# A change to a kernel

A Trainium2 kernel in raw Bass. Each change is traced through the code before it is run; then its result is given, and at the end why.

## The inputs

From the reference program:

~~~python
D_MODEL = 1024
BATCH = 1
SEQ = 256
DEPTH = 1
HEAD_DIM = 64
ATTN_GROUPS = ((128, 1), (512, 4), (2048, 16))
N_GROUPS = len(ATTN_GROUPS)
ATTN_HEADS_PER_GROUP = 4
ATTN_GROUP_WIDTH = ATTN_HEADS_PER_GROUP * HEAD_DIM
Q_BLOCK = 128
ROPE_THETA = 10000.0
RWKV_HEADS = 8
RWKV_WIDTH = RWKV_HEADS * HEAD_DIM
DECAY_LORA = 32
ICLR_LORA = 32
GATE_LORA = 96
RWKV_GN_EPS = 64e-5
D_FF = 4 * D_MODEL
PLE_DIM = 256
NORM_EPS = 1e-6
ATTN_QKV_COLS = 3 * N_GROUPS * ATTN_GROUP_WIDTH
RWKV_SPLITS = (RWKV_WIDTH, 2 * RWKV_WIDTH, 3 * RWKV_WIDTH,
               3 * RWKV_WIDTH + DECAY_LORA, 3 * RWKV_WIDTH + DECAY_LORA + ICLR_LORA)
RWKV_COLS = 3 * RWKV_WIDTH + DECAY_LORA + ICLR_LORA + GATE_LORA
GATE_COLS = 2 * D_MODEL
IN_COLS = ATTN_QKV_COLS + RWKV_COLS + GATE_COLS
SB_HEADS = 4
DSA_HEADS = 4
NSA_HEADS = 4
BRANCH_WIDTH = 4 * HEAD_DIM
IDX_HEADS = 4
IDX_DIM = 64
DSA_TOPK = 256
CMP_LEN = 32
CMP_STRIDE = 16
CMP_HIDDEN = 128
SEL_LEN = 64
SEL_TOPN = 16
WINDOW = 512
def setup_inputs(seed=0):
    out = dict(first_inputs(seed))
    for name, value in second_inputs(seed + 1).items():
        if name != "x":
            out[name + "_2"] = value
    return out
def setup_inputs(seed=0):
    import zlib
    import numpy as np
    out = dict(_drawn_inputs(seed))
    spreads = {}
    factors = {'rwkv_k_k': 6.16,
     'rwkv_k_a': 3.393,
     'rwkv_ln_w': 3.925,
     'rwkv_ln_b': 4.059,
     'mix_post_norm': 3.843,
     'ffn_pre_norm': 4.05,
     'ffn_post_norm': 4.598,
     'ple_post_norm': 4.829,
     'norm_mix_2': 3.307,
     'cmp_pos_k_2': 8.0,
     'cmp_w1_k_2': 3.588,
     'cmp_w2_k_2': 3.198,
     'cmp_pos_v_2': 6.583,
     'norm_mem_q_2': 8.0,
     'norm_mem_kv_2': 8.0,
     'norm_ffn_2': 2.813}
    for name, (base, spread) in spreads.items():
        noise = np.random.default_rng([zlib.crc32(name.encode()), seed]).standard_normal(out[name].shape)
        drawn = base * np.exp(spread * noise) if base else spread * noise
        out[name] = __import__('jax').numpy.asarray(drawn.astype(out[name].dtype))
    for name, factor in factors.items():
        out[name] = (out[name] * factor).astype(out[name].dtype)
    return out
~~~

## The kernel

This version passes the check below. Parts that the changes do not touch are left out, as marked.

~~~python
from contextlib import ExitStack
import itertools
import math
import numpy as np
import concourse.bass as bass
from concourse import mybir
F32 = mybir.dt.float32
F32R = mybir.dt.float32r
ALU = mybir.AluOpType
ACT = mybir.ActivationFunctionType
AX = mybir.AxisListType.X
NEG = -1e30
# ... lines 13 to 44 left out
    same = r // 64 == s // 64
# ... lines 46 to 94 left out
    def up(self, *name, by=1):
        self.n += by
        assert self.value.setdefault(name, self.n) == self.n, (self.handle, name)
        return self.handle
    def land(self, *name):
        return self.up(*name, by=16)
    def at(self, *name):
        assert self.value[name] if Count.known else True, name
        return self, self.value.get(name, 0)
# ... lines 104 to 107 left out
    def wait_ge(self, count, value):
        if self.past.get(count, 0) < value:
            self.past[count] = value
            self.e.wait_ge(count.handle, value)
class Blank:
    def then_inc(self, sem, by=1):
        return self
    def wait_ge(self, sem, value):
        return self
# ... lines 117 to 139 left out
        more = self.go("side", side)
# ... lines 141 to 148 left out
        sides, k, more = list(sides), 0, True
# ... lines 150 to 164 left out
def rep(ap, n):
    return ap.unsqueeze(1).broadcast_to([ap.shape[0], n, ap.shape[1]])
def halves(bank):
    return bank.rearrange("p (a b) -> p a b", a=2)
# ... lines 169 to 178 left out
def program(nc, A, consts, vecs, pt, out):
    with ExitStack() as ctx:
# ... lines 181 to 185 left out
        PSUM = ctx.enter_context(nc.psum_tensor("psum", [128, 8, 512], F32))
# ... lines 187 to 285 left out
        half_rows = [slice(0, 64), slice(64, 128)]
# ... lines 287 to 291 left out
        QA = view3(P + 20736, 4, 256)
        vt = view3(P + 21760, 2, 660)
        memK = view3(P + 25128, 2, 256)
        memV = view3(P + 25640, 2, 256)
        rz2 = [view3(P + 23080 + 1024 * i, 2, 256) for i in range(2)]
        rt2 = [view3(P + 23592 + 1024 * i, 2, 256) for i in range(2)]
        oC = view3(P, 6, 256)
        Z, SPL, TM = view(P + 26152, 1536), view(P + 27688, 1536), view(P + 29224, 1536)
        z4, s4 = [x.rearrange("p (h t) -> p h t", h=4) for x in (Z, SPL)]
# ... lines 301 to 323 left out
        oM = view3(P + 18432, 2, 256)
# ... lines 325 to 393 left out
        main_pe, main_act, main_dve, main_pool = [count("main_" + n) for n in ("pe", "act", "dve", "pool")]
# ... lines 395 to 400 left out
        stick_pe, stick_act, stick_dve = [count("stick_" + n) for n in ("pe", "act", "dve")]
        dsa_pe, dsa_act, dsa_dve = [[count(f"dsa{i}_" + n) for i in range(2)] for n in ("pe", "act", "dve")]
        cmp_pe, cmp_act, cmp_dve, cmp_pool = [count("cmp_" + n) for n in ("pe", "act", "dve", "pool")]
        nsa_pe, nsa_act, nsa_dve = [[count(f"nsa{i}_" + n) for i in range(2)] for n in ("pe", "act", "dve")]
        mem_pe, mem_act, mem_dve = [count("mem_" + n) for n in ("pe", "act", "dve")]
# ... lines 406 to 498 left out
        def tensor_program(e, turns):
# ... lines 500 to 502 left out
            def bank(b):
                for event in free[b]:
                    q.wait_ge(*event)
                return PSUM[:, b, :]
# ... lines 507 to 705 left out
            def rwkv():
# ... lines 707 to 750 left out
                for i in range(2):
                    def chain(p):
                        half = half_rows[p]
# ... lines 754 to 812 left out
                    q.wait_ge(*rw_act.at("vt", 1))
# ... lines 814 to 868 left out
            def attention():
                for i in range(2):
                    for hh in range(2):
                        W = 128 * (i + 1)
                        nb = 3 * (i + 1)
                        for par in range(2):
                            half = half_rows[par]
# ... lines 876 to 887 left out
                        for par in range(2):
                            q.wait_ge(*at_dve.at("e", i, hh, par))
                            for b0 in range(0, nb, 4):
# ... lines 891 to 895 left out
                                t.then_inc(at_pe.up("t", i, hh, par, b0), 1)
                                free[b] = [at_act.at("t", i, hh, par, b0)]
                            yield
                        for par in range(2):
                            half = half_rows[par]
# ... lines 901 to 903 left out
                            q.wait_ge(*main_act.at("v", 1, 1))
# ... lines 905 to 913 left out
            def up(tag, key, K, l, wait, freed):
                for i in range(2):
                    for n in range(2):
                        b = next(pg)
                        p = bank(b)
                        wait(i)
                        for k in range(K):
                            q.wait_ge(*landed(*key(k // 2)))
                            t = mm(p, l[:, k, 128 * i:128 * i + 128],
                                   slot(held(*key(k // 2)))[:, 1024 * (k % 2) + 512 * n:1024 * (k % 2) + 512 * n + 512], k == 0, k == K - 1)
                        t.then_inc(up_pe.up(tag, i, n), 1)
                        free[b] = freed(i, n)
                        yield
# ... lines 927 to 931 left out
            def gates_up():
                for r in range(4):
                    yield from token_range(st1, 14 + 2 * r, 2, 512, lambda i, r=r: [main_act.at("g1", r, i)], nothing)
# ... lines 935 to 973 left out
            def read2(n):
                return [main_act.at("qa", n) if n < 2 else rope_act.at("in2", n)]
            turns.beside(head("in2", (0, 1, 2, 3), read2, lambda n: rotate2(n - 1)), seam("in2", 1), 5)
            def main_b():
                for n in range(4, 8):
                    yield from feature_chunk(st2, n - 4, next(pg), plan_2[n][1], read2(n), lambda n=n: rotate2(n - 1))
                yield from token_range(st2, 4, 2, 464, lambda i: [main_act.at("vt2", i), main_dve.at("vt2", i)], lambda: rotate2(7))
            turns.alone(main_b())
            pa2 = itertools.cycle((2, 3, 4))
            def gates_main():
# ... lines 984 to 1001 stand in the diff
                    b0 = next(pa2)
                    p = bank(b0)
                    q.wait_ge(*stick_dve.at("sp"))
                    for g in range(2):
# ... lines 1006 to 1008 left out
                    t.then_inc(stick_pe.up("c", hp, 0), 1)
                    free[b0] = [stick_dve.at("w", hp, 0)]
                    b1 = next(pa2)
                    p = bank(b1)
                    for g in range(2):
                        t = mm(p[:, 128 * g:128 * g + 128], LI, s4[:, 2 * hp + g, 256:384], True, True)
                    t.then_inc(stick_pe.up("c", hp, 1), 1)
# ... lines 1016 to 1046 stand in the diff
                for j in range(W // 128):
                    b = next(pool)
                    p = bank(b)
                    q.wait_ge(*event)
                    for h in range(4):
                        t = tr(p[:, 128 * h:128 * h + 128], E[:, h, 128 * j:128 * j + 128])
                    t.then_inc(done.up(name, j), 1)
                    free[b] = [freed(j)]
            def dsa(i):
# ... lines 1056 to 1061 left out
                scores(dsa_pe[i], "s", i, 0, 6, W, lambda par: dsa_dve[i].at("s", 2 + par))
                yield
                turn4(dsa_pe[i], "t", E, W, dsa_dve[i].at("e"), pa2, lambda j: dsa_act[i].at("t", j))
                yield
                b = next(pa2)
                p = bank(b)
                q.wait_ge(*main_dve.at("vt2", 1))
                q.wait_ge(*dsa_act[i].at("t", i))
                for j in range(i + 1):
                    t = mm(p, vt[:, j, 256:384], eT[:, 512 * j:512 * j + 512], j == 0, j == i)
                t.then_inc(dsa_pe[i].up("o"), 1)
                free[b] = [dsa_dve[i].at("o", 1)]
                yield
            def nsa_keys():
# ... lines 1076 to 1078 left out
                for s in range(2):
                    q.wait_ge(*w1_in[s].at(1))
                    for h in range(2):
                        half = half_rows[h]
                        for l in range(16):
                            t = mm(p[h][0:15, 0:128], blk[half, 16 * s + l, :], w1_sb[half, l, :], s == 0 and l == 0, s == 1 and l == 15)
# ... lines 1085 to 1101 left out
            def nsa(i):
# ... lines 1103 to 1111 left out
                for par in range(2):
                    half = half_rows[par]
# ... lines 1114 to 1120 left out
                q.wait_ge(*nsa_dve[i].at("ec"))
# ... lines 1122 to 1129 left out
                for br in (1, 2):
                    scores(nsa_pe[i], ("s", br), i, 4, 7 + br, W, lambda par: nsa_dve[i].at(("s", br), 2 + par))
                    yield
                    turn4(nsa_pe[i], ("t", br), E, W, nsa_dve[i].at(("e", br)), pa2, lambda j: nsa_act[i].at(("t", br), j))
                    yield
                    q.wait_ge(*main_dve.at("vt2", 1))
                    q.wait_ge(*nsa_act[i].at(("t", br), i))
                    for j in range(i + 1):
                        t = mm(po, vt[:, j, 256 + 128 * br:384 + 128 * br], eT[:, 512 * j:512 * j + 512], False, br == 2 and j == i)
                    t.then_inc(nsa_pe[i].up(("o", br)), 1)
                    yield
                free[ob] = [nsa_dve[i].at("o", 1)]
            turns.drive(gates_main(), nsa_keys(), dsa(1), dsa(0), stick())
            def up2(b):
# ... lines 1144 to 1146 left out
                return up(b, lambda k: ("up2", b), 2, oC[:, 2 * b:2 * b + 2, :], wait,
# ... lines 1148 to 1164 left out
            def product(name, b, rhs, events, freed):
# ... lines 1166 to 1177 left out
                t.then_inc(mem_pe.up(name), 1)
                free[b] = freed
                yield
            turns.beside(product("k", 0, memT, [seam_dve.at("mk", i, b) for i in range(2) for b in range(2)], [mem_act.at("k")]),
                         seam("mq", 1), 5)
            turns.alone(product("q", 1, uT, [seam_dve.at("mq", i, b) for i in range(2) for b in range(2)], [mem_act.at("q")]))
            pm = [itertools.cycle((2, 3, 4)), itertools.cycle((5, 6, 7))]
            def mem_side(i):
                E, eT = mem_E[i], mem_eT[i]
                banks = [next(pm[i]) for _ in range(2)]
# ... lines 1188 to 1198 stand in the diff
                    b = next(pm[i])
                    p = bank(b)
                    q.wait_ge(*mem_dve.at("e", i))
                    for h in range(4):
                        t = tr(p[:, 128 * h:128 * h + 128], E[:, h, 128 * j:128 * j + 128])
                    t.then_inc(mem_pe.up("t", i, j), 1)
# ... lines 1205 to 1222 stand in the diff
                turns.go("mem", s)
            p = [bank(0), bank(1)]
            q.wait_ge(*landed("mem_v"))
            w3 = slot3(held("mem_v"), 8, 256)
# ... lines 1227 to 1229 left out
            t.then_inc(mem_pe.up("v"), 1)
            free[0], free[1] = [mem_act.at("v", 0)], [mem_act.at("v", 1)]
            turns.drive(*sides)
            def mem_out(i, banks):
# ... lines 1234 to 1241 stand in the diff
                    yield
                t.then_inc(mem_pe.up("y", i), 1)
                for n in range(2):
                    free[banks[n]] = [seam_dve.at("fn", i, "add", n)]
# ... lines 1246 to 1250 left out
        def scalar_program(e, turns):
            q = Waits(e)
            pa, pg = itertools.cycle((2, 3, 4)), itertools.cycle((0, 1))
            def bank(b):
                return PSUM[:, b, :]
# ... lines 1256 to 1259 left out
            def copy(o, a):
                return e.activation(o, a, ACT.Copy)
# ... lines 1262 to 1266 left out
            def turn_parts(tag, i):
                for b in range(2):
                    n = 5 + (2 * i + b) % 3
                    q.wait_ge(*wo_pe.at(tag, "t", i, b))
                    copy(WO[tag][2][:, 4 * b:4 * b + 4, 128 * i:128 * i + 128], quarters(bank(n))).then_inc(wo_act.up(tag, "th", i, b), 1)
                    yield
            def split(st, j):
# ... lines 1274 to 1280 left out
                for h in range(2):
                    r = slice(nk // 2 * h, nk // 2 * (h + 1))
                    copy(hi[:, r, 0:w], whole[:, r, 0:w]).then_inc(split_act.up(st.tag, j, h), 1)
            def split_u(st, i):
# ... lines 1285 to 1287 left out
                copy(st.uh[:, :, a], uT[:, :, a]).then_inc(split_act.up(st.tag, "u", i), 1)
# ... lines 1289 to 1323 left out
            def split_wo(tag, n, *events):
# ... lines 1325 to 1328 left out
                for h in range(2):
                    c = slice(1024 * h, 1024 * h + 1024)
                    copy(hi[:, c], whole[:, c]).then_inc(wo_act.up(tag, "hi", n, h), 1)
            def split_down(tag, k, hid_at, last):
# ... lines 1333 to 1335 left out
                if k >= K - 8:
                    q.wait_ge(*last)
                elif k >= 3:
                    q.wait_ge(*down_pe.at(tag, 1, k - 3))
                copy(rview(base, 1024), slot(held(tag, k // 2))[:, 1024 * (k % 2):1024 * (k % 2) + 1024]).then_inc(down_act.up(tag, "wh", k), 1)
                q.wait_ge(*hid_at(k))
                copy(rview(base + 1024, 256), hid[:, k, :]).then_inc(down_act.up(tag, "ah", k), 1)
# ... lines 1343 to 1352 left out
            for i in range(2):
                for n in range(2):
                    q.wait_ge(*ple_pe.at(i, n))
                    copy(pE[:, i, 512 * n:512 * n + 512], bank(2 + (2 * i + n) % 3)).then_inc(ple_act.up(i, n), 1)
# ... lines 1357 to 1361 left out
            def z_read(s, b):
# ... lines 1363 to 1366 left out
                for n, (p, j, m) in enumerate(pieces):
                    copy(ZS[s % 2][0:p, j:j + m, 1:257], halves(bank(b))[0:p, j:j + m, :]).then_inc(z_act.up(s, n), 1)
# ... lines 1369 to 1373 left out
            def rope_read(tag, n, m, b, zs):
                if n >= (2 if tag == "qk" else 4):
                    q.wait_ge(*rope_pool.at(tag, n - 2))
                copy(zs, halves(bank(b))[:, 0:m, :]).then_inc(rope_act.up(tag, n), 1)
            def qkv():
# ... lines 1379 to 1381 left out
                def read_v(r, w):
                    return lambda i, p: copy(vtok[:, i, 512 * r:512 * r + w], p[:, 0:w]).then_inc(main_act.up("v", r, i), 1)
# ... lines 1384 to 1386 left out
            def rwkv():
# ... lines 1388 to 1400 left out
                for h in range(2):
                    p = bank(next(rw_bank))
                    q.wait_ge(*rw_pe.at("g", h))
                    copy(G4[:, 512 * h:512 * h + 512], p).then_inc(rw_act.up("g", h), 1)
# ... lines 1405 to 1412 left out
                for i in range(2):
                    p = bank(next(rw_bank))
                    q.wait_ge(*rw_pe.at("vt", i))
                    copy(VT[:, i, :], p).then_inc(rw_act.up("vt", i), 1)
# ... lines 1417 to 1436 left out
                for n in range(2):
# ... lines 1438 to 1440 left out
                    copy(BK[:, n, :], p).then_inc(rw_act.up("bk", n), 1)
                    yield
                for i in range(2):
                    def chain(p):
# ... lines 1445 to 1450 left out
                        for lv in range(6):
# ... lines 1452 to 1455 left out
                            copy(Xt, bank(b)).then_inc(rw_act.up("xt", i, p, lv), 1)
                            if lv < 5:
                                b = next(rw_bank)
                                copy(Xa, bank(b)).then_inc(rw_act.up("xa", i, p, lv), 1)
# ... lines 1460 to 1467 left out
                    copy(Y, p).then_inc(rw_act.up("y", i), 1)
# ... lines 1469 to 1482 left out
            def attention():
                for i in range(2):
                    for hh in range(2):
# ... lines 1486 to 1494 left out
                        for par in range(2):
                            for b0 in range(0, nb, 4):
                                k = min(4, nb - b0)
                                p = bank(next(pa))
                                q.wait_ge(*at_pe.at("t", i, hh, par, b0))
                                copy(at_eT[par][:, 128 * b0:128 * (b0 + k)], p[:, 0:128 * k]).then_inc(at_act.up("t", i, hh, par, b0), 1)
                            yield
                        for par in range(2):
                            half = half_rows[par]
                            p = bank(next(pa))
                            q.wait_ge(*at_pe.at("o", i, hh, par))
                            copy(o_attn[half, hh, 128 * i:128 * i + 128], p[half, 0:128]).then_inc(at_act.up("o", i, hh, par), 1)
# ... lines 1507 to 1512 left out
            def gates_up():
                for r in range(4):
                    def read(i, p):
                        act(gates[:, i, 512 * r:512 * r + 512], p, ACT.Sigmoid).then_inc(main_act.up("g1", r, i), 1)
# ... lines 1517 to 1556 left out
            def relu2(n, b):
                if n >= 2:
                    q.wait_ge(*main_dve.at("ff", n - 2))
                act(rl[n % 2], halves(bank(b)), ACT.Relu).then_inc(main_act.up("ff", n), 1)
            def swiglu(n, b):
                if n >= 2:
                    q.wait_ge(*main_dve.at("fn", n - 2))
                act(sl[n % 2], bank(b)[:, 0:256], ACT.Sigmoid).then_inc(main_act.up("fn", n), 1)
# ... lines 1565 to 1572 left out
            def down_first(tag, hid_at, last):
                for k in range(2, DOWN[tag][2]):
                    split_down(tag, k, hid_at, last)
# ... lines 1576 to 1605 left out
            def read2(n, b):
                if n < 2:
                    copy(QA[:, 2 * n:2 * n + 2, :], halves(bank(b))).then_inc(main_act.up("qa", n), 1)
# ... lines 1609 to 1612 left out
            def read_vt(i, p):
                copy(vt[:, i, 0:256], p[:, 0:256])
                act(g12[:, 12 * i:12 * i + 12], p[:, 448:460], ACT.Sigmoid).then_inc(main_act.up("vt2", i), 1)
# ... lines 1616 to 1621 left out
            pa2 = itertools.cycle((2, 3, 4))
            def gates_main():
                for r in range(6):
                    def read(i, p):
# ... lines 1626 to 1637 stand in the diff
                q.wait_ge(*stick_act.at("exp"))
                act(TM, TM, ACT.Ln, bias=1.0).then_inc(stick_act.up("ln"), 1)
                yield
                for hp in range(2):
                    next(pa2), next(pa2)
                    yield
                for hp in range(2):
                    for n in range(2):
# ... lines 1646 to 1657 stand in the diff
                    act(E[:, h, :], E[:, h, :], ACT.Exp, scale=-1.0, bias=nm[:, h:h + 1], accum=den[:, h:h + 1]) \
                        .then_inc(done_a.up(name[1], h), 1)
            def turn4(done_a, done_p, name, eT, W, pool):
                for j in range(W // 128):
                    p = bank(next(pool))
                    q.wait_ge(*done_p.at(name, j))
                    copy(eT[:, 512 * j:512 * j + 512], p).then_inc(done_a.up(name, j), 1)
            def dsa(i):
# ... lines 1666 to 1668 left out
                banks = [next(pa2) for _ in range(2)]
                for par in range(2):
                    q.wait_ge(*dsa_pe[i].at("rel", par))
                    act(rel[:, par::2, 0:W], halves(bank(banks[par]))[:, :, 0:W], ACT.Relu).then_inc(dsa_act[i].up("rel", par), 1)
# ... lines 1673 to 1675 left out
                next(pa2), next(pa2)
                softmax4(dsa_act[i], dsa_dve[i], ("s", "x"), E, nm, den)
                yield
                turn4(dsa_act[i], dsa_pe[i], "t", eT, W, pa2)
                yield
                next(pa2)
# ... lines 1682 to 1691 left out
            def nsa(i):
# ... lines 1693 to 1695 left out
                next(pa2), next(pa2)
                q.wait_ge(*nsa_dve[i].at("c0"))
                act(EC, EC, ACT.Exp).then_inc(nsa_act[i].up("c"), 1)
                yield
                p = bank(next(pa2))
                q.wait_ge(*nsa_pe[i].at("ct"))
                copy(eTc[0:15, :], p[0:15, :]).then_inc(nsa_act[i].up("ct"), 1)
                yield
                for br in (1, 2):
                    next(pa2), next(pa2)
                    softmax4(nsa_act[i], nsa_dve[i], (("s", br), ("x", br)), E, nm, den)
                    yield
                    turn4(nsa_act[i], nsa_pe[i], ("t", br), eT, W, pa2)
                    yield
                    yield
            turns.drive(gates_main(), nsa_keys(), dsa(1), dsa(0), stick())
# ... lines 1712 to 1718 stand in the diff
            turns.alone(ups[1])
            split_wo("wo2", 2)
            split_wo("wo2", 3, up_dve.at(0, 1, 1))
            for _ in range(3):
# ... lines 1723 to 1740 left out
            def product(name, b, dst):
                for _ in range(3):
                    yield
                q.wait_ge(*mem_pe.at(name))
                copy(dst, halves(bank(b))).then_inc(mem_act.up(name), 1)
# ... lines 1746 to 1748 left out
            pm = [itertools.cycle((2, 3, 4)), itertools.cycle((5, 6, 7))]
            def mem_side(i):
                nm, den, rden = sm_mem[i]
                E, eT = mem_E[i], mem_eT[i]
                next(pm[i]), next(pm[i])
                for h in range(4):
                    q.wait_ge(*mem_dve.at("s", i, h))
                    act(E[:, h, :], E[:, h, :], ACT.Exp, scale=-1.0, bias=nm[:, h:h + 1], accum=den[:, h:h + 1]) \
                        .then_inc(mem_act.up("x", i, h), 1)
                yield
                for j in range(2):
                    p = bank(next(pm[i]))
# ... lines 1761 to 1772 stand in the diff
                turns.go("mem", s)
            q.wait_ge(*mem_pe.at("v"))
            for i in range(2):
                copy(memV[:, i, :], bank(i)[:, 0:256]).then_inc(mem_act.up("v", i), 1)
# ... lines 1777 to 1786 left out
        def vector_program(e, turns):
            q = Waits(e)
            pa, pg = itertools.cycle((2, 3, 4)), itertools.cycle((0, 1))
            def bank(b):
                return PSUM[:, b, :]
# ... lines 1792 to 1794 left out
            def stt(o, a, s, b, op0, op1):
                return e.scalar_tensor_tensor(out=o, in0=a, scalar=s, in1=b, op0=op0, op1=op1)
# ... lines 1797 to 1802 left out
            def post_norm(tag, i, y, h, hsrc):
# ... lines 1804 to 1807 left out
                ts(rs, rs, 1.0 / 1024, EPS, ALU.mult, ALU.add).then_inc(seam_dve.up(tag, i, "pm"), 1)
                q.wait_ge(*seam_pool.at(tag, i, "pr"))
                q.wait_ge(*gain_in[tag].at("gain"))
                for n in range(2):
                    c = slice(512 * n, 512 * n + 512)
                    stt(XN[:, i, c], y[n], rs, gain[tag][:, c], ALU.mult, ALU.mult).then_inc(seam_dve.up(tag, i, "pt", n), 1)
# ... lines 1814 to 1893 left out
            def rotate(tag, n, m, dst, sin):
                q.wait_ge(*rope_pe.at(tag, n))
                tt(dst, halves(bank(5 + n % 3))[:, 0:m, :], rep(sin, m), ALU.mult).then_inc(rope_dve.up(tag, n), 1)
# ... lines 1897 to 2086 left out
            def up(tag, events, read):
                for i in range(2):
                    for n in range(2):
                        p = bank(next(pg))
                        q.wait_ge(*up_pe.at(tag, i, n))
                        for event in events:
                            q.wait_ge(*event)
                        read(i, n, p)
                        yield
# ... lines 2096 to 2143 left out
            def relu2(n, b):
                q.wait_ge(*main_act.at("ff", n))
                tt(hid1[:, 2 * n:2 * n + 2, :], halves(bank(b)), rl[n % 2], ALU.mult).then_inc(main_dve.up("ff", n), 1)
            def swiglu(n, b):
                p, s = bank(b), sl[n % 2]
                q.wait_ge(*main_act.at("fn", n))
# ... lines 2150 to 2194 left out
            def read_vt(i, p):
                q.wait_ge(*main_act.at("vt2", i))
                for d in range(2):
                    e.tensor_copy(vt[:, i, 256:640].rearrange("p (n d v) -> p n d v", n=3, d=2)[:, :, d, :],
                                  p[:, 256:448].rearrange("p (n v) -> p n v", n=3)).then_inc(main_dve.up("vt2", i, d), 1)
                ts(wsc[:, 4 * i:4 * i + 4], p[:, 460:464], 0.0625, None, ALU.mult, None).then_inc(main_dve.up("vt2", i), 1)
# ... lines 2201 to 2205 left out
            turns.alone(main_b())
            pa2 = itertools.cycle((2, 3, 4))
            def gates_main():
                for r in range(6):
# ... lines 2210 to 2223 stand in the diff
                for hp in range(2):
                    hs = slice(2 * hp, 2 * hp + 2)
                    p = bank(next(pa2))
                    q.wait_ge(*stick_pe.at("c", hp, 0))
                    tt(z4[:, hs, 0:256], z4[:, hs, 0:256], halves(p), ALU.subtract).then_inc(stick_dve.up("w", hp, 0), 1)
                    p = bank(next(pa2))
                    q.wait_ge(*stick_pe.at("c", hp, 1))
                    tt(z4[:, hs, 256:384], z4[:, hs, 256:384], p[:, 0:256].rearrange("p (h t) -> p h t", h=2), ALU.subtract) \
# ... lines 2232 to 2240 stand in the diff
                    o = 256 * (h // 2)
                    e.tensor_tensor_reduce(E[:, h, :], banks[h % 2][:, o:o + W], mask, -0.125, 3e38, ALU.add, ALU.min, nm[:, h:h + 1]) \
                        .then_inc(done_d.up(name[0], h), 1)
                q.wait_ge(*done_a.at(name[1], 3))
# ... lines 2245 to 2250 left out
            def spread(done_d, p, br, i):
                for par in range(2):
                    half = half_rows[par]
                    e.tensor_copy(oC[half, 2 * br:2 * br + 2, 128 * i:128 * i + 128], quarters(p)[half, par::2, :]).then_inc(done_d.up("o", par), 1)
            def dsa(i):
# ... lines 2256 to 2259 left out
                done = dsa_dve[i]
                next(pa2), next(pa2)
                for par in range(2):
                    q.wait_ge(*dsa_act[i].at("rel", par))
                for j in range(2):
                    q.wait_ge(*main_dve.at("vt2", j))
                src = msk
                for h in range(4):
                    if h:
                        q.wait_ge(*done.at("acc", h - 1))
                    stt(acc[:, 0:W], rel[:, h, 0:W], wsc[:, 4 * i + h:4 * i + h + 1], src, ALU.mult, ALU.add).then_inc(done.up("acc", h), 1)
                    src = acc[:, 0:W]
                yield
                q.wait_ge(*done.at("acc", 3))
                for r in range(8):
                    if r:
                        q.wait_ge(*done.at("taken", r - 1))
                    e.max(m8, acc[:, 0:W]).then_inc(done.up("max", r), 1)
                    q.wait_ge(*done.at("max", r))
                    e.match_replace(acc[:, 0:W], m8, acc[:, 0:W], TAKEN).then_inc(done.up("taken", r), 1)
                    if r % 2:
                        yield
                q.wait_ge(*done.at("taken", 7))
                ts(add[:, 0:W], acc[:, 0:W], TAKEN, NEG, ALU.is_gt, ALU.mult).then_inc(done.up("add0"), 1)
                q.wait_ge(*done.at("add0"))
                tt(add[:, 0:W], add[:, 0:W], msk, ALU.add).then_inc(done.up("add"), 1)
                q.wait_ge(*done.at("add"))
                banks = [bank(next(pa2)) for _ in range(2)]
                softmax4(dsa_act[i], done, dsa_pe[i], ("s", "x", "e"), E, banks, W, add[:, 0:W], nm, den, rden, None)
                yield
                for j in range(W // 128):
                    next(pa2)
                yield
                p = bank(next(pa2))
# ... lines 2294 to 2319 left out
            def nsa(i):
# ... lines 2321 to 2324 left out
                done = nsa_dve[i]
                gi = g12[:, 12 * i:12 * i + 12].rearrange("p (h b) -> p h b", b=3)
                for par in range(2):
                    p = bank(next(pa2))
                    q.wait_ge(*nsa_pe[i].at("c", par))
                    stt(EC[:, par::2, :], p[:, 0:32].rearrange("p (h n) -> p h n", h=2)[:, :, 0:15], 0.125,
                        rep(const(C_CMA + 15 * i, 15), 2), ALU.mult, ALU.add).then_inc(done.up("c", par), 1)
                q.wait_ge(*done.at("c", 1))
                e.tensor_reduce(mx, EC, AX, ALU.max).then_inc(done.up("cm"), 1)
                q.wait_ge(*done.at("cm"))
                tt(EC, EC, bc(mx, 15), ALU.subtract).then_inc(done.up("c0"), 1)
                q.wait_ge(*nsa_act[i].at("c"))
                tt(EC, EC, rep(const(C_CMM + 15 * i, 15), 4), ALU.mult).then_inc(done.up("c2"), 1)
                q.wait_ge(*done.at("c2"))
                e.tensor_reduce(mx, EC, AX, ALU.add).then_inc(done.up("c3"), 1)
                q.wait_ge(*done.at("c3"))
                ts(mx, mx, 1e-30, None, ALU.max, None).then_inc(done.up("c4"), 1)
                q.wait_ge(*done.at("c4"))
                e.reciprocal(mx, mx).then_inc(done.up("c5"), 1)
                q.wait_ge(*done.at("c5"))
                q.wait_ge(*main_act.at("vt2", i))
                tt(mx, mx, gi[:, :, 0], ALU.mult).then_inc(done.up("c6"), 1)
                q.wait_ge(*done.at("c6"))
                tt(EC, EC, bc(mx, 15), ALU.mult).then_inc(done.up("ec"), 1)
# ... lines 2349 to 2377 left out
            gated2 = [main_act.at("g2", 5, 1)]
# ... lines 2379 to 2411 left out
            pm = [itertools.cycle((2, 3, 4)), itertools.cycle((5, 6, 7))]
            def mem_side(i):
# ... lines 2414 to 2416 left out
                banks = [bank(next(pm[i])) for _ in range(2)]
                for h in range(4):
                    q.wait_ge(*mem_pe.at("s", i, h % 2))
# ... lines 2420 to 2422 left out
                q.wait_ge(*mem_act.at("x", i, 3))
                e.reciprocal(rden, den).then_inc(mem_dve.up("r", i), 1)
                q.wait_ge(*mem_dve.at("r", i))
                tt(E, E, bc(rden, 256), ALU.mult).then_inc(mem_dve.up("e", i), 1)
                yield
# ... lines 2428 to 2435 stand in the diff
                turns.go("mem", s)
            turns.drive(*sides)
            def mem_out():
                for _ in range(2):
                    yield
            turns.alone(mem_out())
            turns.beside(mem_out(), seam_add("fn", 0, mem_pe.at("y", 0), (0, 2), "norm_ffn_2"), 99)
            turns.beside(ff_in("fn", swiglu, "dn2"), seam_add("fn", 1, mem_pe.at("y", 1), (1, 3), "norm_ffn_2"), 5)
            down_first("dn2")
            def final(i, banks):
# ... lines 2446 to 2453 left out
                stt(XN[:, i, :], H[:, i, :], rs, gain["fi"], ALU.mult, ALU.mult).then_inc(seam_dve.up("fi", i, "y"), 1)
# ... lines 2455 to 2457 left out
        def gpsimd_program(e, turns):
# ... lines 2459 to 2512 left out
            def rope(tag, n, m, zs, t1, cos):
                q.wait_ge(*rope_act.at(tag, n))
                tt(t1, zs, rep(cos, m), ALU.mult).then_inc(rope_pool.up(tag, n, "cos"), 1)
# ... lines 2516 to 2553 left out
            def rwkv():
# ... lines 2555 to 2566 left out
                tt(A4, A4, KK, ALU.mult).then_inc(rw_pool.up("b0"), 1)
# ... lines 2568 to 2574 left out
                for i in range(2):
                    def chain(p):
# ... lines 2577 to 2580 left out
                        tt(quarters(Xa), quarters(Xa), rep(ident, 4), ALU.add).then_inc(rw_pool.up("xa", i, p), 1)
                        q.wait_ge(*rw_dve.at("Xt", i, p))
                        tt(quarters(Xt), quarters(Xt), rep(ident, 4), ALU.add).then_inc(rw_pool.up("xt", i, p), 1)
# ... lines 2584 to 2714 left out
            turns.alone(steps(4))
            root("fi", 1, "nr", "nm", 4)
        def z_last(s):
            return 2 * order_z[s] + 1
# ... lines 2719 to 2725 stand in the diff
            f(Blank(), turns)
        for turns in logs:
            assert turns.log == logs[0].log
        for c in counts:
# ... lines 2730 to 2774 left out
~~~

## The check

Each version is built for the chip and then run in the instruction-level simulator with its race detector on. The run must end, and the outputs must be finite and agree with the reference within bounds. A version can fail by a data race, a semaphore race, a deadlock, NaN or inf, wrong values, a read of memory that it has not written, or a refusal by the build. The simulator fills memory that was never written with NaN and refuses most reads of bytes that still belong to an earlier tile.

## Change 1, to the kernel above

~~~diff
--- before.py
+++ after.py
@@ -984,18 +984,25 @@
                 for r in range(6):
                     yield from token_range(st2, 6 + 2 * r, 2, 512, lambda i, r=r: [main_act.at("g2", r, i)], nothing)
             def stick():
+                bs = [next(pa2) for _ in range(3)]
+                p0, p1 = [bank(b) for b in bs[:2]], bank(bs[2])
+                q.wait_ge(*main_act.at("qa", 1))
+                for hh in range(2):
+                    for par in range(2):
+                        qT = QA[half_rows[par], hh, :]
+                        t = mm(p0[par][:, 256 * hh:256 * hh + 256], QA[half_rows[par], 2 + hh, 0:128], qT, True, True)
+                        if hh == 1:
+                            t.then_inc(stick_pe.up("s", par), 1)
+                for hh in range(2):
+                    for par in range(2):
+                        o = 256 * par + 128 * hh
+                        t = mm(p1[:, o:o + 128], QA[half_rows[par], 2 + hh, 128:256], QA[half_rows[par], hh, 128:256], True, True)
+                t.then_inc(stick_pe.up("s", 2), 1)
                 for par in range(2):
-                    half = half_rows[par]
-                    b0, b1 = next(pa2), next(pa2)
-                    p0, p1 = bank(b0), bank(b1)
-                    q.wait_ge(*main_act.at("qa", 1))
-                    for hh in range(2):
-                        kT, qT = QA[half, 2 + hh, :], QA[half, hh, :]
-                        mm(p0[:, 256 * hh:256 * hh + 256], kT[:, 0:128], qT[:, 0:256], True, True)
-                        t = mm(p1[:, 128 * hh:128 * hh + 128], kT[:, 128:256], qT[:, 128:256], True, True)
-                    t.then_inc(stick_pe.up("s", par), 1)
-                    free[b0], free[b1] = [stick_dve.at("z", par, 0)], [stick_dve.at("z", par, 1)]
-                    yield
+                    free[bs[par]] = [stick_dve.at("z", par, 0)]
+                free[bs[2]] = [stick_dve.at("z", 1, 1)]
+                yield
+                yield
                 yield
                 LI, ONE = const(C_LI, 128), const(C_ONE, 128)
                 for hp in range(2):
@@ -1016,31 +1023,35 @@
                     free[b1] = [stick_dve.at("w", hp, 1)]
                     yield
                 yield
-                for par in range(2):
-                    half = half_rows[par]
-                    b0 = next(pa2)
-                    p = bank(b0)
-                    q.wait_ge(*stick_act.at("w"))
-                    for i in range(2):
-                        q.wait_ge(*main_act.at("vt2", i))
-                    for hh in range(2):
-                        h, o = 2 * hh + par, 256 * hh
-                        mm(p[half, o:o + 256], vt[:, 0, 64 * h:64 * h + 64], z4[:, h, 0:256], True, False)
-                        t = mm(p[half, o + 128:o + 256], vt[:, 1, 64 * h:64 * h + 64], z4[:, h, 256:384], False, True)
-                    t.then_inc(stick_pe.up("o", par), 1)
-                    free[b0] = [stick_act.at("o", par)]
-                    yield
+                b0 = next(pa2)
+                p = bank(b0)
+                q.wait_ge(*stick_act.at("w"))
+                for i in range(2):
+                    q.wait_ge(*main_act.at("vt2", i))
+                for hh in range(2):
+                    o = 256 * hh
+                    for par in range(2):
+                        h = 2 * hh + par
+                        mm(p[half_rows[par], o:o + 256], vt[:, 0, 64 * h:64 * h + 64], z4[:, h, 0:256], True, False)
+                    for par in range(2):
+                        h = 2 * hh + par
+                        t = mm(p[half_rows[par], o + 128:o + 256], vt[:, 1, 64 * h:64 * h + 64], z4[:, h, 256:384], False, True)
+                t.then_inc(stick_pe.up("o"), 1)
+                free[b0] = [stick_act.at("o")]
+                yield
+                yield
             def scores(done, name, i, qc, kc_, W, freed):
                 banks = [next(pa2) for _ in range(2)]
                 for b in banks:
                     bank(b)
                 q.wait_ge(*rope_pool.at("in2", 7))
-                for par in range(2):
-                    half = half_rows[par]
-                    for hh in range(2):
+                for hh in range(2):
+                    for par in range(2):
+                        half = half_rows[par]
                         t = mm(PSUM[:, banks[par], 256 * hh:256 * hh + W], RC[half, qc + hh, 128 * i:128 * i + 128],
                                RC[half, kc_, 0:W], True, True)
-                    t.then_inc(done.up(name, par), 1)
+                        if hh == 1:
+                            t.then_inc(done.up(name, par), 1)
                 for par in range(2):
                     free[banks[par]] = [freed(par)]
             def turn4(done, name, E, W, event, pool, freed):
@@ -1188,11 +1199,12 @@
                 for b in banks:
                     bank(b)
                 q.wait_ge(*mem_act.at("q"))
-                for par in range(2):
-                    half = half_rows[par]
-                    for hh in range(2):
+                for hh in range(2):
+                    for par in range(2):
+                        half = half_rows[par]
                         t = mm(PSUM[:, banks[par], 256 * hh:256 * hh + 256], mq[half, hh, 128 * i:128 * i + 128], memK[half, hh, :], True, True)
-                    t.then_inc(mem_pe.up("s", i, par), 1)
+                        if hh == 1:
+                            t.then_inc(mem_pe.up("s", i, par), 1)
                     free[banks[par]] = [mem_dve.at("s", i, 2 + par)]
                 yield
                 for j in range(2):
@@ -1205,18 +1217,17 @@
                     free[b] = [mem_act.at("t", i, j)]
                 yield
                 e4 = eT.rearrange("p (j h t) -> p j h t", j=2, h=4)
-                for par in range(2):
-                    half = half_rows[par]
-                    b = next(pm[i])
-                    p = bank(b)
-                    q.wait_ge(*mem_act.at("v", 1))
-                    q.wait_ge(*mem_act.at("t", i, 1))
-                    for hh in range(2):
-                        h = 2 * hh + par
-                        for j in range(2):
-                            t = mm(p[half, 128 * hh:128 * hh + 128], memV[:, j, 64 * h:64 * h + 64], e4[:, j, h, :], j == 0, j == 1)
-                    t.then_inc(mem_pe.up("o", i, par), 1)
-                    free[b] = [mem_act.at("o", i, par)]
+                b = next(pm[i])
+                p = bank(b)
+                q.wait_ge(*mem_act.at("v", 1))
+                q.wait_ge(*mem_act.at("t", i, 1))
+                for hh in range(2):
+                    for j in range(2):
+                        for par in range(2):
+                            h = 2 * hh + par
+                            t = mm(p[half_rows[par], 128 * hh:128 * hh + 128], memV[:, j, 64 * h:64 * h + 64], e4[:, j, h, :], j == 0, j == 1)
+                t.then_inc(mem_pe.up("o", i), 1)
+                free[b] = [mem_act.at("o", i)]
                 yield
             sides = [mem_side(0), mem_side(1)]
             for s in sides:
@@ -1234,8 +1245,7 @@
                 for n in range(2):
                     p = bank(banks[n])
                     q.wait_ge(*landed("mem_o", n))
-                    for par in range(2):
-                        q.wait_ge(*mem_act.at("o", i, par))
+                    q.wait_ge(*mem_act.at("o", i))
                     w3 = slot3(held("mem_o", n), 2, 512)
                     for k in range(2):
                         t = mm(p, oM[:, k, 128 * i:128 * i + 128], w3[:, k, :], k == 0, k == 1)
@@ -1626,12 +1636,12 @@
                         act(half_of(gate2[r // 2], i, r % 2), p, ACT.Sigmoid).then_inc(main_act.up("g2", r, i), 1)
                     yield from token_range(st2, 6 + 2 * r, 2, read)
             def stick():
+                for _ in range(3):
+                    next(pa2)
+                yield
+                yield
                 for par in range(2):
-                    next(pa2), next(pa2)
-                    yield
-                for par in range(2):
-                    for n in range(2):
-                        q.wait_ge(*stick_dve.at("z", par, n))
+                    q.wait_ge(*stick_dve.at("z", par, 1))
                 act(TM, Z, ACT.Abs).then_inc(stick_act.up("abs"), 1)
                 q.wait_ge(*stick_act.at("abs"))
                 act(TM, TM, ACT.Exp, scale=-1.0).then_inc(stick_act.up("exp"), 1)
@@ -1646,12 +1656,11 @@
                         q.wait_ge(*stick_dve.at("w", hp, n))
                 act(Z, Z, ACT.Exp).then_inc(stick_act.up("w"), 1)
                 yield
-                for par in range(2):
-                    half = half_rows[par]
-                    p = bank(next(pa2))
-                    q.wait_ge(*stick_pe.at("o", par))
-                    copy(oC[half, 0:2, :], halves(p)[half]).then_inc(stick_act.up("o", par), 1)
-                    yield
+                p = bank(next(pa2))
+                q.wait_ge(*stick_pe.at("o"))
+                copy(oC[:, 0:2, :], halves(p)).then_inc(stick_act.up("o"), 1)
+                yield
+                yield
             def softmax4(done_a, done_d, name, E, nm, den):
                 for h in range(4):
                     q.wait_ge(*done_d.at(name[0], h))
@@ -1712,7 +1721,7 @@
             ups = [up_steps() for _ in range(3)]
             for _ in range(3):
                 turns.go("up", ups[0])
-            everything = [stick_act.at("o", 1), dsa_dve[0].at("o", 1), dsa_dve[1].at("o", 1), nsa_dve[0].at("o", 1), nsa_dve[1].at("o", 1)]
+            everything = [stick_act.at("o"), dsa_dve[0].at("o", 1), dsa_dve[1].at("o", 1), nsa_dve[0].at("o", 1), nsa_dve[1].at("o", 1)]
             split_wo("wo2", 0, *everything)
             turns.alone(ups[0])
             split_wo("wo2", 1)
@@ -1761,12 +1770,9 @@
                     q.wait_ge(*mem_pe.at("t", i, j))
                     copy(eT[:, 512 * j:512 * j + 512], p).then_inc(mem_act.up("t", i, j), 1)
                 yield
-                for par in range(2):
-                    half = half_rows[par]
-                    p = bank(next(pm[i]))
-                    q.wait_ge(*mem_pe.at("o", i, par))
-                    copy(oM[half, :, 128 * i:128 * i + 128], p[half, 0:256].rearrange("p (h t) -> p h t", h=2)) \
-                        .then_inc(mem_act.up("o", i, par), 1)
+                p = bank(next(pm[i]))
+                q.wait_ge(*mem_pe.at("o", i))
+                copy(oM[:, :, 128 * i:128 * i + 128], p[:, 0:256].rearrange("p (h t) -> p h t", h=2)).then_inc(mem_act.up("o", i), 1)
                 yield
             sides = [mem_side(0), mem_side(1)]
             for s in sides:
@@ -2210,14 +2216,17 @@
                     yield from token_range(st2, 6 + 2 * r, 2, nothing, nothing)
             def stick():
                 st = const(C_ST, 384)
+                p0, p1 = [bank(next(pa2)) for _ in range(2)], bank(next(pa2))
                 for par in range(2):
-                    p0, p1 = bank(next(pa2)), bank(next(pa2))
-                    zz = z4[:, par::2, :]
                     q.wait_ge(*stick_pe.at("s", par))
-                    stt(zz[:, :, 0:256], halves(p0), 0.125, rep(st[:, 0:256], 2), ALU.mult, ALU.add).then_inc(stick_dve.up("z", par, 0), 1)
-                    stt(zz[:, :, 256:384], p1[:, 0:256].rearrange("p (h t) -> p h t", h=2), 0.125, rep(st[:, 256:384], 2),
+                    stt(z4[:, par::2, 0:256], halves(p0[par]), 0.125, rep(st[:, 0:256], 2), ALU.mult, ALU.add) \
+                        .then_inc(stick_dve.up("z", par, 0), 1)
+                q.wait_ge(*stick_pe.at("s", 2))
+                for par in range(2):
+                    stt(z4[:, par::2, 256:384], halves(p1)[:, par, :].rearrange("p (h t) -> p h t", h=2), 0.125, rep(st[:, 256:384], 2),
                         ALU.mult, ALU.add).then_inc(stick_dve.up("z", par, 1), 1)
-                    yield
+                yield
+                yield
                 q.wait_ge(*stick_act.at("ln"))
                 stt(SPL, Z, 0.0, TM, ALU.max, ALU.add).then_inc(stick_dve.up("sp"), 1)
                 yield
@@ -2232,9 +2241,9 @@
                         .then_inc(stick_dve.up("w", hp, 1), 1)
                     yield
                 yield
-                for par in range(2):
-                    next(pa2)
-                    yield
+                next(pa2)
+                yield
+                yield
             def softmax4(done_a, done_d, done_p, name, E, banks, W, mask, nm, den, rden, gate):
                 for h in range(4):
                     q.wait_ge(*done_p.at(name[0], h % 2))
@@ -2428,8 +2437,7 @@
                 for j in range(2):
                     next(pm[i])
                 yield
-                for par in range(2):
-                    next(pm[i])
+                next(pm[i])
                 yield
             sides = [mem_side(0), mem_side(1)]
             for s in sides:
@@ -2719,7 +2727,7 @@
         def v8_of(x):
             return v8(x)[:, :, 0:1]
         def attended(b):
-            return ([stick_act.at("o", 1)], [dsa_dve[i].at("o", 1) for i in range(2)], [nsa_dve[i].at("o", 1) for i in range(2)])[b]
+            return ([stick_act.at("o")], [dsa_dve[i].at("o", 1) for i in range(2)], [nsa_dve[i].at("o", 1) for i in range(2)])[b]
         logs = [Turns() for _ in range(4)]
         sync_program(Blank())
         for f, turns in zip((gpsimd_program, scalar_program, tensor_program, vector_program), logs):
~~~

### Trace

1. The hunks in order.
   - Tensor `stick` scores: four bank takes in two steps become three takes in one. `p1` is shared by both `par`, and a third event `("s", 2)` is added.
   - Tensor `stick` output: two banks become one, with event `"o"`.
   - `scores`: loops swapped to `hh` outer, `par` inner.
   - Tensor `mem_side` scores: same swap. The `free` line keeps its indentation.
   - Tensor `mem_side` output: one bank, event `("o", i)`.
   - `mem_out`: one wait on that event.
   - Scalar `stick`: bank takes, z waits, and one 128-partition copy into `oC`.
   - `everything`: new name.
   - Scalar `mem_side`: one copy into `oM`.
   - Vector `stick` and `mem_side`: takes, z order, new `p1` columns.
   - `attended`: new name.

2. Are takes and yields equal on the engines for `stick`?
   - Tensor: 3 takes, yield, yield, then the kept yield; 2 takes and a yield per `hp`; yield; 1 take, yield, yield.
   - Scalar: 3 takes, yield, yield; the Ln part, yield; 2 takes and a yield twice; the Exp of `Z`, yield; 1 take, yield, yield.
   - Vector: 3 takes, yield, yield; `"sp"`, yield; 2 takes and a yield twice; yield; 1 take, yield, yield.
   
   All give eight steps with takes 3,0,0,2,2,0,1,0, so the shared cycle (2,3,4) stays aligned. The gpsimd steps are left out, but the yield total is still eight.

3. z regions and values.
   - `p0[par]` holds `hh` at columns 256*hh, which `halves(p0[par])` reads into heads `par` and `par+2`.
   - In `p1`, `o = 256*par + 128*hh` gives 0, 256, 128, 384 in issue order. `halves(p1)[:, par, :]` split into h=2, t=128 reads 0/128 for par 0 and 256/384 for par 1. These are heads `par`, `par+2` again.
   
   The widths fit one 512-column bank. Each vector op has one PSUM tensor input and writes SBUF.

4. z events. The vector increments come as (0,0), (1,0), (0,1), (1,1), relative values 1 to 4. Scalar waits for (0,1) and (1,1), values 3 and 4. Value 4 needs all four increments, so the removed waits on (par,0) are covered. `free[bs[2]]` is event (1,1), the last reader of `p1`. `free[bs[par]]` is (par,0), the only reader of that bank.

5. Do the score matmuls collide among themselves?
   - In the first group, par 0 takes operands from partitions 0:64 and writes `p0[0]`. Par 1 takes 64:128 and writes `p0[1]`. Different row tiles go to different banks.
   - In the second group, `QA[half_rows[par], 2 + hh, 128:256]` and its query partner also start at partition 0 for par 0 and 64 for par 1, but each output is `p1[:, o:o + 128]`, all 128 partitions of the one bank `bs[2]`.
   
   With banks (2,3,4) the sequence is: rows 0:64 into bank 4 columns 0:128, rows 64:128 into bank 4 columns 256:384, rows 0:64 into columns 128:256, rows 64:128 into columns 384:512. No wait stands between them, and the only increment comes after the fourth.

6. Does tensor queue order close step 5? The Trainium skill's TensorE page gives ordered starts and ends, but it also gives about 4 ns between starts on different row tiles, with each matmul streaming its columns. So two neighbours run at the same time. The PSUM page says two TensorE writes from different row tiles of one tiling mode into one bank and quadrant raise `PSUM_COLLISION`, seen at four or more fp32 columns per matmul, and leaves the ordering to software. Here each matmul has 128 columns and touches all four quadrants. Disjoint columns do not help, because the rule goes by bank and quadrant. The removed code gave each `par` its own `p1`, in separate banks. The question stays open as a fault.

7. `stick` output. Both `par` use K=128 operands (`vt[:, 0, ...]`), so no row tiling separates them. They differ in output partitions 0:64 and 64:128, which are column tiles, and different column tiles may share a bank. For hh=0 each half gets a start over columns 0:256 and then an accumulate over 128:256. The par 1 start clears bits only in its own two quadrants. The hh=1 start clears the bits after hh=0 is complete and leaves its data. Scalar waits for `"o"`, issued on the last matmul, then copies `halves(p)` into `oC[:, 0:2, :]`, both [128, 2, 256].

8. `scores`. The swap puts par 0 in `banks[0]` and par 1 in `banks[1]`. Each increment falls at hh=1, after that bank's second matmul, so names and values keep their order. No bank is shared by row tiles.

9. `mem_side` scores. `free[banks[par]]` now stands after the inner loop, so `par` is 1 both times and `free[banks[0]]` keeps its old event. Can bank 2 (i=0) be overwritten early? The pool goes 2,3 for scores, 4,2 for transposes, 3 for output. The transposes wait on `mem_dve.at("e", i)`. That value follows the four `"s"` reductions on the same count, and `"e"` is issued after scalar's `("x", i, 3)`, which followed `("s", i, 3)`. The read of bank 2 is therefore finished. Bank 3 has `("s", i, 3)`. The same trace holds for 5,6,7. The stale entry causes no race.

10. `mem_side` output. Order per hh is j=0 par 0, j=0 par 1, j=1 par 0, j=1 par 1. Starts hit separate quadrant pairs and no group is cut. Takes are 2,2,1 with three yields on tensor, scalar and vector. `mem_out` waits `("o", i)` before reading `oM`, and that one copy covers both halves. `everything` and `attended` use the only `"o"` event of `stick_act`, so `split_wo` still waits for the complete `oC[:, 0:2, :]`.

11. Weighing. The bank rotation, z values, output groups and the stale `free` entry all close. What remains is the shared `p1`: four unordered-in-time writes from two row tiles into one bank and its four quadrants, issued back to back in the first step of `stick`. It would come before any wrong output is compared. The doubt is whether the race detector models concurrency between row tiles; if it does not, the values are right and the version would pass. The forecast is a PSUM bank conflict on `bs[2]`.

Verdict before the run: it fails with a data race (chance of passing: 40 in 100).

### Result

The version failed with a data race.

~~~text
PsumBankConflict: PSUM bank conflict (core 0): PE WRITE(psum) and the earlier PE WRITE(psum) both use PSUM bank 2, partitions 0-31, and nothing orders them: the earlier instruction is PE instruction #3245 and engine PE is only synchronized with PE instructions through #3234. PSUM collision: two Tensor Engine matmuls from different row tiles (stationary operands at SBUF partitions 0 and 64, tiling mode 64x128) write the same PSUM bank quadrant (partitions 0-127 and 0-127) without ordering. The PE array runs different row tiles of one tiling mode concurrently; on trn2 this is NRT error 1004 (PSUM_COLLISION) at 4 or more fp32 columns per matmul and silently wrong sums at 1-2 columns.
Prior Instruction I-5611 :  PE Matmult out=[dt.float32@psum_set+1024:[[4096, 128], [1, 128]]] in=[dt.float32@high_set+9088:[[19488, 64], [1, 128]], dt.float32@high_set+9600:[[19488, 64], [1, 128]]] start_tensor_calc=True stop_tensor_calc=True tile_size=(64, 128) tile_position=(0, 0) 
Current Instruction I-5612 :  PE Matmult out=[dt.float32@psum_set+1280:[[4096, 128], [1, 128]]] in=[dt.float32@high_set+1256320:[[19488, 64], [1, 128]], dt.float32@high_set+1256832:[[19488, 64], [1, 128]]] start_tensor_calc=True stop_tensor_calc=True tile_size=(64, 128) tile_position=(64, 0) 
~~~

## Trying a fix

Steps 5 and 6 found it: PE #3245 and the write before it hit bank 2 (psum_set+1280, +1024) from SBUF partitions 64 and 0, both through shared `p1`. With only three banks in the rotation, the repair keeps `p1` and supplies a completion wait between the `par` groups.

~~~diff
--- before.py
+++ after.py
@@ -994,9 +994,11 @@
                         if hh == 1:
                             t.then_inc(stick_pe.up("s", par), 1)
-                for hh in range(2):
-                    for par in range(2):
+                for par in range(2):
+                    if par:
+                        q.wait_ge(*stick_pe.at("s", 2))
+                    for hh in range(2):
                         o = 256 * par + 128 * hh
                         t = mm(p1[:, o:o + 128], QA[half_rows[par], 2 + hh, 128:256], QA[half_rows[par], hh, 128:256], True, True)
-                t.then_inc(stick_pe.up("s", 2), 1)
+                    t.then_inc(stick_pe.up("s", 2 + par), 1)
                 for par in range(2):
                     free[bs[par]] = [stick_dve.at("z", par, 0)]
@@ -2222,5 +2224,5 @@
                     stt(z4[:, par::2, 0:256], halves(p0[par]), 0.125, rep(st[:, 0:256], 2), ALU.mult, ALU.add) \
                         .then_inc(stick_dve.up("z", par, 0), 1)
-                q.wait_ge(*stick_pe.at("s", 2))
+                q.wait_ge(*stick_pe.at("s", 3))
                 for par in range(2):
                     stt(z4[:, par::2, 256:384], halves(p1)[:, par, :].rearrange("p (h t) -> p h t", h=2), 0.125, rep(st[:, 256:384], 2),
~~~

The two row-0 matmuls complete before the wait for `("s", 2)` lets the row-64 pair start, so each row tile has bank 2 alone. Vector now waits for `("s", 3)`, the last write of `p1`. The extra increment shifts later `stick_pe` values by one, which named events absorb. Takes and yields stay equal. The remaining risk is a fault hidden behind this one, in the merged output banks or the stale `free` entry of `mem_side`, both of which traced clean. Chance of passing: 86 in 100.

The patched version passed the check.

The run confirms that a completion wait between the `par` groups removes the conflict; the patched version was not run on a chip. It cures the fault and gives up the overlap of the two row tiles within `p1`. "PE #3245 and the write before it" is false: #3245 is the earlier write, at +1024 from partition 0. The misplaced `free` line of `mem_side` remains to mend; no run tested the other hunks alone.

## Why change 1 failed

The deciding rule is in the message and in the Trainium skill's PSUM page: two TensorE writes from different row tiles of one tiling mode may not share a bank and quadrant unordered, and disjoint columns do not help.

Before the change each `par` took its own `p1` through `bank`, which waits for the last reader of the bank. A bank taken again from the cycle of three therefore never received writes from both row tiles unordered.

A chip would meet the fault too: for matmuls of four or more fp32 columns, and here there are 128, the page's measured result is error 1004. This kernel on a chip is not run.

The trace in hindsight. Steps 5 and 6 decided it, and both hold on the cause.

Step 5's example "rows 0:64 into bank 4 columns 0:128" does not match the run: the message puts that write in bank 2. The example takes the first three banks of the cycle for `stick`, but `pa2` is shared with the other generators. With `bs[2]` equal to 2, the cycle gives `bs` = 3, 4, 2. The cause is unaffected.

The doubt in step 11, whether the checker models concurrent row tiles, is settled: it does. The stale `free` entry of step 9 remains in the patched version, and the check raised nothing there.

To carry over. When a change merges PSUM banks or interleaves matmuls whose operands lie in different row tiles, such as those at partitions 0 and 64 here, check that writes from two row tiles of one tiling mode to one bank and quadrant have a completion wait or an explicit drain between them, even when their columns are disjoint.
